# A change to a kernel

A Trainium2 kernel in raw Bass. Each change is traced through the code before it is run; then its result is given, and at the end why.

## The inputs

From the reference program:

~~~python
D_MODEL = 1024
BATCH = 1
SEQ = 1024
DEPTH = 1
DEC_BATCH = 8
DEC_SEQ = 4
PAST_LEN = 4096
PAGE_SIZE = 128
HEAD_DIM = 64
ATT_WIDTH = D_MODEL // 2
N_HEADS_A = ATT_WIDTH // HEAD_DIM
N_IDX_HEADS = 8
D_IDX = 64
IDX_ROPE = 32
ROPE_BASE = 10000.0
TOPK_MAX = 256
Q_BLOCK = 128
NUM_BUCKETS = 32
MAX_DISTANCE = 128
SSM_WIDTH = D_MODEL // 2
SSM_HEAD_DIM = 64
SSM_HEADS = SSM_WIDTH // SSM_HEAD_DIM
SSM_GROUPS = 2
D_STATE = 128
CONV_W = 4
CONV_CH = SSM_WIDTH + 2 * SSM_GROUPS * D_STATE
CHUNK = 128
MIX_WIDTH = ATT_WIDTH + SSM_WIDTH
EPS = 1e-6
SPLIT_WIDTHS = (ATT_WIDTH, ATT_WIDTH, ATT_WIDTH, ATT_WIDTH, N_IDX_HEADS * D_IDX, D_IDX, N_IDX_HEADS, SSM_WIDTH, CONV_CH, SSM_HEADS)
IN_COLS = sum(SPLIT_WIDTHS)
kernel_name = "hymba_dsa_ssd_sandwich_step"
_drawn_inputs = setup_inputs
def setup_inputs(seed: int = 0) -> dict:
    key = jax.random.key(seed)
    ks = jax.random.split(key, 20)
    f32 = jnp.float32
    n_pages = PAST_LEN // PAGE_SIZE
    n_pool = (5 * DEC_BATCH * n_pages + 3) // 4
    def nrm(k, shape, s):
        return jax.random.normal(k, shape, f32) * s
    dt0 = jnp.exp(jax.random.uniform(ks[12], (DEPTH, SSM_HEADS), f32, math.log(1e-3), math.log(1e-1)))
    return {
        "x_prompt": nrm(ks[0], (BATCH, SEQ, D_MODEL), 1.0),
        "x_sample": nrm(ks[1], (DEC_BATCH, DEC_SEQ, D_MODEL), 1.0),
        "cache_k": nrm(ks[2], (DEPTH, n_pool, PAGE_SIZE, N_HEADS_A, HEAD_DIM), 1.0),
        "cache_v": nrm(ks[3], (DEPTH, n_pool, PAGE_SIZE, N_HEADS_A, HEAD_DIM), 1.0),
        "cache_kidx": nrm(ks[4], (DEPTH, n_pool, PAGE_SIZE, D_IDX), 1.0),
        "state_ssm": nrm(ks[5], (DEPTH, DEC_BATCH, SSM_HEADS, SSM_HEAD_DIM, D_STATE), 0.5),
        "state_conv": nrm(ks[6], (DEPTH, DEC_BATCH, CONV_W - 1, CONV_CH), 1.0),
        "page_table": jax.random.permutation(ks[7], n_pool)[:DEC_BATCH * n_pages].reshape(DEC_BATCH, n_pages).astype(jnp.int32),
        "g_pre": 1.0 + nrm(ks[8], (DEPTH, D_MODEL), 0.05),
        "w_in": nrm(ks[9], (DEPTH, D_MODEL, IN_COLS), D_MODEL ** -0.5),
        "conv_w": nrm(ks[10], (DEPTH, CONV_W, CONV_CH), CONV_W ** -0.5),
        "conv_b": nrm(ks[11], (DEPTH, CONV_CH), 0.02),
        "dt_bias": dt0 + jnp.log(-jnp.expm1(-dt0)),
        "a_log": jnp.log(jax.random.uniform(ks[13], (DEPTH, SSM_HEADS), f32, 1.0, 16.0)),
        "d_skip": 1.0 + nrm(ks[14], (DEPTH, SSM_HEADS), 0.1),
        "g_ssm": 1.0 + nrm(ks[15], (DEPTH, SSM_WIDTH), 0.05),
        "w_out": nrm(ks[16], (DEPTH, MIX_WIDTH, D_MODEL), MIX_WIDTH ** -0.5),
        "g_post": 1.0 + nrm(ks[17], (DEPTH, D_MODEL), 0.05),
        "rel_bias": nrm(ks[18], (NUM_BUCKETS, N_HEADS_A), 0.5),
    }
def setup_inputs(seed=0):
    import zlib
    import numpy as np
    out = dict(_drawn_inputs(seed))
    spreads = {}
    factors = {}
    for name, (base, spread) in spreads.items():
        noise = np.random.default_rng([zlib.crc32(name.encode()), seed]).standard_normal(out[name].shape)
        drawn = base * np.exp(spread * noise) if base else spread * noise
        out[name] = __import__('jax').numpy.asarray(drawn.astype(out[name].dtype))
    for name, factor in factors.items():
        out[name] = (out[name] * factor).astype(out[name].dtype)
    return out
~~~

## The kernel

This version passes the check below. Parts that the changes do not touch are left out, as marked.

~~~python
from contextlib import ExitStack
import numpy as np
import concourse.bass as bass
from concourse import mybir
F32 = mybir.dt.float32
F16 = mybir.dt.float16
U32 = mybir.dt.uint32
I32 = mybir.dt.int32
ALU = mybir.AluOpType
ACT = mybir.ActivationFunctionType
X_AXIS = mybir.AxisListType.X
P = 128
D_MODEL = 1024
SEQ = 1024
BD, TD = 8, 4
NS = BD * TD
ROWS = SEQ + NS
NT = SEQ // P
PAST, PAGE = 4096, 128
NPAGE = PAST // PAGE
H, DH = 8, 64
# ... lines 22 to 24 left out
AW = H * DH
# ... lines 26 to 28 left out
KT = D_MODEL // P
# ... lines 30 to 35 left out
NG = 8
# ... lines 37 to 40 left out
def shape_constants():
# ... lines 42 to 74 left out
    for d in range(TD):
        s[f"dist{d}"] = (same & (t[None] - t[:, None] == d)).astype(f)
    r = np.arange(2 * P)
    s["rep"] = (np.arange(NS)[:, None] == (r // H)[None]).astype(f)
    c["small"] = np.concatenate([s[n] for n in SMALL], 1).astype(f)
    rr = np.arange(P)
# ... lines 81 to 87 stand in the diff
def small_at(name):
    at = 0
    for n, w in SMALL.items():
        if n == name:
            return at, at + w
        at += w
def build(nc, i, o):
    offs = [P * (n * (n + 1) // 2) for n in range(NT + 1)]
    proj = o["proj"]
    w_v = i["w_in"][0].rearrange("(k p) n -> p k n", p=P)
    zs = nc.dram_tensor("z_gate", [ROWS, 512], F32, kind="Internal").ap()
# ... lines 99 to 105 stand in the diff
    V = nc.vector
    with ExitStack() as ctx:
        def sb(name, shape, dt=F32):
            return ctx.enter_context(nc.sbuf_tensor(name, shape, dt))
# ... lines 110 to 114 left out
        XB = sb("XB", [P, 9 * 1024])
        R2 = sb("R2", [P, 8192])
        QIT = sb("QIT", [P, 4, SEQ])
        KIT = sb("KIT", [P, ROWS])
        SC = sb("scores", [P, offs[NT]])
        WK = sb("WK", [P, 4096])
        ident = sb("ident_sb", [P, P])
        upto = sb("upto_sb", [P, P])
        after = sb("after_sb", [P, P])
        negdiag = sb("negdiag_sb", [P, P])
        rope = sb("rope_sb", [P, NT + 1, 64])
# ... lines 126 to 132 stand in the diff
        QITS = sb("QITS", [P, BD, 32])
        pidx = sb("pidx", [P, 4], U32)
# ... lines 135 to 148 left out
        qblk = sb("qblk", [P, 4, NS, 2])
        kTs = sb("kTs", [P, 4, NS])
# ... lines 151 to 158 stand in the diff
        drow = sb("drow", [P, 3, H])
        dtf = sb("dtf", [P, NT + 1, H])
        Adt = sb("Adt", [P, NT + 1, H])
        ps = ctx.enter_context(nc.psum_tensor("ps", [P, 8, 512], F32))
# ... lines 163 to 167 left out
        X = [WK[:, 2048 * n:2048 * n + 576].rearrange("p (h d) -> p h d", d=DH) for n in range(2)]
# ... lines 169 to 177 left out
        SS = XB[0:NS, 4096:4096 + KEYS]
        kits = [R2[:, 4096 * n:4096 * n + 4096].rearrange("p (t g) -> p t g", g=P) for n in range(2)]
        srelu = [WK[:, 2048 + 512 * n:2560 + 512 * n] for n in range(2)]
        QITf = QIT[:, :, :].rearrange("p c r -> p (c r)")
# ... lines 182 to 206 left out
        G = [hTf[:, 512 * n:512 * n + 512] for n in range(NG)]
        qT = Wf[:, 0:4096].rearrange("p (c r) -> p c r", c=4)
        kT = [Wf[:, 4096:8192].rearrange("p (c r) -> p c r", c=4), hTf[:, 4096:8192].rearrange("p (c r) -> p c r", c=4)]
        vN = XB[:, 0:4096].rearrange("p (t n) -> p t n", t=NT)
        qnat = XB[:, 4096:8192].rearrange("p (t n) -> p t n", t=NT)
        knat = [XB[:, a + 512 * n:a + 512 * n + 512] for a in (2048, 4096) for n in range(4)]
        gate = XB[:, 4096:8192].rearrange("p (t n) -> p t n", t=NT)
        near = WK[:, 0:2048].rearrange("p (h k) -> p h k", h=H)
        nearrev, flip = R2[:, 0:2048].rearrange("p (h k) -> p h k", h=H), R2[:, 2048:2176]
        aout = [WK[:, 3072 + 512 * n:3584 + 512 * n] for n in range(2)]
        lg, Pr, PT, MB = ([R2[:, 2048 * a + 1024 * n:2048 * a + 1024 * n + 1024] for n in range(2)] for a in range(4))
# ... lines 218 to 223 stand in the diff
        Pback = QITf[:, 2880:3392]
        Pnew = QITf[0:NS, 3392:3648]
# ... lines 226 to 231 stand in the diff
        cw = ropef[:, 32:72].rearrange("p (c w) -> p c w", c=8)
        st2 = ropef[:, 72:162].rearrange("p (s t) -> p s t", s=5)
        EX = ropef[:, 162:354].rearrange("p (a t h) -> p a t h", a=3, h=H)
        EXs = ropef[0:NS, 354:370].rearrange("p (a h) -> p a h", a=2)
        ones = KIT[:, 896:1024]
        acc = [R2[:, 2048 + ROWS * n:2048 + ROWS * (n + 1)] for n in range(2)]
# ... lines 238 to 252 left out
        YG = SC[:, :].rearrange("p (t n) -> p t n", t=NT + 1)
# ... lines 254 to 262 left out
        Xds = QITf[0:NS, 2368:2880]
        CTm = QITf[:, 3392:3904].rearrange("p (g b q) -> p g b q", g=2, b=BD)
        X2s = KIT[0:NS, 0:512]
        AdtX = KIT[0:NS, 512:1024]
        BNm = WK[0:NS, 2048:4096].rearrange("p (b n) -> p b n", b=BD)
# ... lines 268 to 275 stand in the diff
        s_const = sem("s_const")
        s_x = [sem(f"s_x{t}") for t in range(NT + 1)]
# ... lines 278 to 317 left out
        for_names = ("gn gnc gnst tn vn qkt qke gsl mb lg ex T pt pv "
# ... lines 319 to 325 stand in the diff
        s_pt16 = sem("s_pt16")
# ... lines 327 to 342 left out
        AUNITS = [(n, h) for n in range(NT) for h in range(H)]
# ... lines 344 to 351 stand in the diff
        with nc.Block() as block:
            @block.sync
            def _(sp):
                loads = [(ident, i["ident"]), (upto, i["upto"]), (after, i["after"]), (negdiag, i["negdiag"]),
# ... lines 356 to 363 left out
                for dst, src in loads:
                    dst = dst if isinstance(dst, bass.AP) else dst[tuple(slice(None) for _ in src.shape)]
                    sp.dma_start(dst, src).then_inc(s_const, 16)
                for g in range(2):
                    src = i["page_table"][4 * g:4 * g + 4, :].rearrange("b (n o) -> (b n) o", o=1)
                    sp.dma_start(ptab[:, g:g + 1], src).then_inc(s_const, 16)
                for t in range(NT + 1):
                    src = i["x_prompt"][0, t * P:(t + 1) * P, :] if t < NT else i["x_sample"].rearrange("b t d -> (b t) d")
# ... lines 372 to 383 left out
                for g in range(2):
                    src = wis[g * 16:(g + 1) * 16, :].rearrange("r (h o) -> (r h) o", o=1)
# ... lines 386 to 440 left out
            def _(pool):
                for t in range(NT + 1):
                    pool.wait_ge(s_rope, 5 * (t + 1))
                    dst = o["kidx_prompt"][0, 0, t * P:(t + 1) * P, :] if t < NT else o["kidx_sample"][0].rearrange("b t d -> (b t) d")
# ... lines 445 to 463 left out
            def _(pe):
# ... lines 465 to 514 left out
                for u, (n, h) in enumerate(UNITS):
                    if u >= 4:
                        pe.wait_ge(s_relu, u - 3)
                    pair, L = 2 * (u % 4), (n + 1) * P
# ... lines 519 to 769 left out
            def _(dve):
                V.memset(stat[:, :], 1.0).then_inc(s_ini, 1)
                V.memset(bis[:, :, :], 1.0).then_inc(s_ini, 1)
                for par, (k_rows, q_rows) in enumerate(zip(KITh, QITSh)):
                    rws = slice(DH * (1 - par), DH * (1 - par) + DH)
# ... lines 775 to 809 left out
                V.tensor_copy(SC[:, 0:P], negdiag[:, :]).then_inc(S_["cm"], 1)
                V.memset(SC[:, P:2 * P], 0.0).then_inc(S_["cm"], 1)
                V.tensor_copy(SC[:, 2 * P:3 * P], negdiag[:, :]).then_inc(S_["cm"], 1)
                V.memset(qblk[:, :, :, :], 0.0).then_inc(S_["sqz"], 1)
                for d in range(TD):
                    V.tensor_tensor(relc[:, d, :], relc[:, d, :], relc[:, TD, :], ALU.subtract).then_inc(S_["rc"], 1)
# ... lines 816 to 837 left out
                for u, (n, h) in enumerate(UNITS):
                    L = (n + 1) * P
# ... lines 840 to 856 left out
                for u in range(4):
# ... lines 858 to 863 left out
                    for n in range(4 * u, 4 * u + 4):
                        _, par, tc = SUNITS[n]
                        a = 64 * (u % 2) + 32 * tc + par
                        dst = SS[:, 0:PAST].rearrange("q (g s) -> q s g", g=NPAGE)[:, a:a + 31:2, :]
                        src = ps[0:NS, 6 + n % 2, :].rearrange("q (s g) -> q s g", g=NPAGE)
# ... lines 869 to 888 left out
                with dve.Fori(0, 2) as j:
                    for q in range(16):
# ... lines 891 to 897 left out
                        for k, n in enumerate(BLOCKS):
                            L = (n + 1) * P
# ... lines 900 to 939 left out
                V.tensor_scalar(slot31[:, :], ps[:, 6, 15 * NS:16 * NS], -1.0, None, ALU.add).then_inc(S_["s31"], 1)
# ... lines 941 to 968 left out
                for ct in range(8):
# ... lines 970 to 973 left out
                    if ct < len(BLOCKS):
                        k, n = ct, BLOCKS[ct]
                        L = (n + 1) * P
# ... lines 977 to 995 left out
        S_ = {n: sem("a_" + n) for n in dict.fromkeys(for_names.split()) if n not in FIRST}
        s_G = [sem(f"s_G{n}") for n in range(NG)]
        with nc.Block() as block:
            @block.sync
            def _(sp):
                sp.dma_start(nearrev, bass.AP(gnr.tensor, 0, [[1, P], [384, H], [1, 2 * P]])).then_inc(S_["tn"], 16)
                sp.dma_start(flip, i["flip"]).then_inc(S_["tn"], 16)
                for n, src in enumerate(("dt_bias", "a_log", "d_skip")):
                    sp.dma_start(drow[:, n, :], i[src].to_broadcast([P, H])).then_inc(S_["dr"], 16)
                for dst, src in ((qs_nat, proj[0, SEQ:ROWS, :]), (ks_nat, proj[1, SEQ:ROWS, :]), (vs_nat, proj[2, SEQ:ROWS, :]),
                                 (gs_nat, proj[3, SEQ:ROWS, :])):
                    sp.dma_start(dst, src).then_inc(S_["sq0"], 16)
                sp.wait_ge(S_["qkt"], 8)
                sp.dma_start(vN, proj[2, 0:SEQ, :].rearrange("(t p) n -> p t n", p=P)).then_inc(S_["vn"], 16)
# ... lines 1010 to 1016 stand in the diff
                        sp.wait_ge(S_["kq"], 2 * (q - 1))
                    sp.dma_start(qbc[q % 2], proj[0, SEQ + q:SEQ + q + 1, :].to_broadcast([P, AW])).then_inc(S_[f"qb{q % 2}"], 16)
                    if q % H == 4 and q > H:
                        block_io(done)
                        done += 1
                for n in range(done, NT):
# ... lines 1023 to 1028 stand in the diff
                for n in range(NT):
                    if n >= 2:
# ... lines 1031 to 1033 left out
                sp.dma_start(zt[0][0:NS, :], zs[SEQ:ROWS, :]).then_inc(S_["z0"], 16)
                sp.wait_ge(S_["kq"], 128)
# ... lines 1036 to 1043 left out
                sp.dma_start(zt[1], i["g_ssm"].to_broadcast([P, 512])).then_inc(S_["gsl2"], 16)
                sp.dma_start(gpost, i["g_post"].to_broadcast([P, D_MODEL])).then_inc(S_["gpl"], 16)
                sp.wait_ge(S_["hfo"], 16)
                ys = o["y_sample"].rearrange("b t d -> (b t) d")
                def load_x(t):
                    src = i["x_prompt"][0, t * P:(t + 1) * P, :] if t < NT else i["x_sample"].rearrange("b t d -> (b t) d")
# ... lines 1050 to 1056 stand in the diff
                    sp.wait_ge(S_["ofb"], t + 1)
                    sp.dma_start(o["y_prompt"][0, t * P:(t + 1) * P, :], fin[t % 2]).then_inc(S_[f"oo{t % 2}"], 16)
# ... lines 1059 to 1061 left out
                sp.dma_start(ys, fin[0][0:NS, :]).then_inc(S_["oo0"], 16)
# ... lines 1063 to 1066 left out
            def _(pool):
# ... lines 1068 to 1076 left out
                for u, (n, h) in enumerate(AUNITS):
                    L, par = (n + 1) * P, u % 2
# ... lines 1079 to 1101 left out
            def _(pe):
# ... lines 1103 to 1120 left out
                for c in range(4):
                    dst = ps[0:NS, 5, 0:2 * P].rearrange("k (q h) -> k q h", h=H)[:, :, 2 * c:2 * c + 2]
# ... lines 1123 to 1138 left out
                pe.wait_ge(S_["exd"], 2)
                pe.wait_ge(S_["avs"], 1)
                pe.wait_ge(S_["sm"], 3)
                def att_qk(u):
                    n, h = AUNITS[u]
                    L = (n + 1) * P
                    if u >= 2:
                        pe.wait_ge(S_["lg"], 2 * (u - 1))
                    for c in range(0, L, 512):
                        w = min(512, L - c)
                        ins = pe.matmul(ps[:, 2 * (u % 2) + c // 512, 0:w], qT[:, h // 2, n * P:(n + 1) * P],
                                        kT[h % 2][:, h // 2, c:c + w], start=True, stop=True)
# ... lines 1151 to 1173 stand in the diff
                    for half in range(2):
                        col = (half * NS + q) * H
# ... lines 1176 to 1192 stand in the diff
                    elif step == AT_LOGITS:
                        pe.wait_ge(S_["LsT"], 1)
                        for grp in range(2):
                            for half in range(2):
                                ins = pe.transpose(ps[:, 7, grp * 256 + half * P:grp * 256 + half * P + P],
# ... lines 1198 to 1205 left out
                    elif step == AT_BACKNEW:
                        pe.wait_ge(S_["PBe"], 1)
                        for grp in range(2):
                            ins = pe.transpose(ps[0:NS, 7, grp * P:(grp + 1) * P], SMx[:, grp, 256:288], ident[:, :])
# ... lines 1210 to 1218 stand in the diff
                pe.wait_ge(S_["tne"], 2)
                for step in range(NA + 3):
                    if step < NA:
                        att_qk(step)
                    if 2 <= step <= NA + 1:
                        att_T(step - 2)
                    if step >= 3:
                        att_pv(step - 3)
# ... lines 1227 to 1232 stand in the diff
                        pe.wait_ge(S_[f"cl{n}"], 16)
                    if n:
                        pe.wait_ge(S_["xTe"], 2 * n)
                    for c in range(4):
                        pe.transpose(ps[:, 6, c * P:(c + 1) * P], cv[:, c, c0:c0 + P], ident[:, :])
# ... lines 1238 to 1320 left out
                for c in range(4):
                    ins = pe.transpose(ps[:, 6, c * NS:(c + 1) * NS], YG[0:NS, NT, c * P:(c + 1) * P], ident[0:NS, 0:NS])
                ins.then_inc(S_["mts"], 1)
                pe.wait_ge(S_["mte"], 1)
# ... lines 1325 to 1351 stand in the diff
            @block.scalar
            def _(act):
                act.wait_ge(S_["tnm"], 1)
                for a in range(2):
                    nc.scalar.copy(near[:, 4 * a:4 * a + 4, :].rearrange("p h k -> p (h k)"),
                                   ps[:, 2 * a:2 * a + 2, :].rearrange("p a k -> p (a k)")).then_inc(S_["tne"], 1)
                for m in range(8):
                    act.wait_ge(S_["qkt"], m + 1)
                    for par in range(2):
                        rws = slice(DH * par, DH * par + DH)
                        nc.scalar.copy(kT[par][rws, :, m * P:(m + 1) * P],
                                       ps[rws, 4 + 2 * (m % 2), :].rearrange("p (c r) -> p c r", c=4)).then_inc(S_["qke"], 1)
# ... lines 1364 to 1372 left out
                nc.scalar.copy(kTs[:, :, :], ps[:, 7, 4 * NS:8 * NS].rearrange("p (c q) -> p c q", c=4)).then_inc(S_["sqe"], 1)
                nc.scalar.activation(gTs[:, :, :], ps[:, 7, 8 * NS:12 * NS].rearrange("p (c q) -> p c q", c=4), ACT.Silu).then_inc(S_["avs"], 1)
                act.wait_ge(S_["exm"], 1)
                nc.scalar.activation(EX.rearrange("p a t h -> p (a t h)"), ps[:, 6, 0:192], ACT.Exp).then_inc(S_["exd"], 1)
                nc.scalar.activation(EXs.rearrange("p a h -> p (a h)"), ps[0:NS, 6, 192:192 + 2 * H], ACT.Exp).then_inc(S_["exd"], 1)
                def soft(u):
                    n, h = AUNITS[u]
                    L = (n + 1) * P
# ... lines 1381 to 1393 stand in the diff
                        act.wait_ge(S_["smx"], 2)
                        for grp in range(2):
                            nc.scalar.activation(SMx[:, grp, :], SMx[:, grp, :], ACT.Exp, bias=smst[:, 1, grp:grp + 1],
                                                 accum_out=smst[:, 2, grp:grp + 1]).then_inc(S_["sme"], 1)
                    elif step == AT_BACK:
                        act.wait_ge(S_["PB"], 1)
                        nc.scalar.copy(Pback, ps[:, 7, :]).then_inc(S_["PBe"], 1)
# ... lines 1401 to 1406 stand in the diff
                for n in range(NT):
# ... lines 1408 to 1412 left out
                    nc.scalar.copy(xN[n % 2], ps[:, 6, :]).then_inc(S_["xTe"], 1)
                    nc.scalar.copy(BN[n % 2], ps[:, 2, 256:512]).then_inc(S_["xTe"], 1)
# ... lines 1415 to 1426 left out
                nc.scalar.copy(xNs, ps[0:NS, 6, :]).then_inc(S_["sc2"], 1)
                nc.scalar.copy(BNs, ps[0:NS, 2, 256:512]).then_inc(S_["sc2"], 1)
                nc.scalar.activation(segEs.rearrange("p h l -> p (h l)"), ps[0:NS, 1, 0:H * NS], ACT.Exp).then_inc(S_["sc2"], 1)
                nc.scalar.activation(cdP[:, :, :].rearrange("p j b -> p (j b)"), ps[:, 1, 256:256 + 4 * BD], ACT.Exp).then_inc(S_["cde"], 1)
                act.wait_ge(S_["stz"], 1)
                for n in range(NT + 1):
                    m = rows(n)
                    act.wait_ge(S_["yg"], n + 1)
                    nc.scalar.activation(segE[n % 2].rearrange("p h l -> p (h l)")[0:m, 0:512], YG[0:m, n, :], ACT.Square,
                                         accum_out=st2[0:m, 0, n:n + 1]).then_inc(S_["sq2"], 1)
                    act.wait_ge(S_["sq2"], n + 1)
                act.wait_ge(S_["rt2"], 2)
# ... lines 1439 to 1454 stand in the diff
                    nc.scalar.activation(fin[t % 2][0:m, :], ps[0:m, pair:pair + 2, :].rearrange("p a b -> p (a b)"), ACT.Square,
                                         accum_out=st2[0:m, 0, NT + 1 + t:NT + 2 + t]).then_inc(S_["osq"], 1)
# ... lines 1457 to 1459 left out
            def _(dve):
                hb = [P, NT + 1, H]
                for par in range(2):
                    V.memset(kT[par][DH * (1 - par):DH * (1 - par) + DH], 0.0).then_inc(S_["kz"], 1)
                V.memset(st2, 1.0).then_inc(S_["stz"], 1)
# ... lines 1465 to 1481 left out
                for d in range(TD):
                    dst = nb3 if d == 0 else nt3
# ... lines 1484 to 1494 left out
                for grp in range(2):
                    V.tensor_tensor(SMx[:, grp, 256:288], ps[:, 5, 256 + NS * grp:256 + NS * grp + NS], msk[:, grp, 0:NS], ALU.add).then_inc(S_["sm"], 1)
                def key_logits(q):
                    dve.wait_ge(S_[f"qb{q % 2}"], 16 * (q // 2 + 1))
                    if q:
                        dve.wait_ge(S_["Lr"], 2 * q)
                    for half in range(2):
                        n = 2 * q + half
                        dve.wait_ge(s_G[n % NG], 16 * (n // NG + 1))
                        V.tensor_tensor(prod[half], G[n % NG], qbc[q % 2], ALU.mult).then_inc(S_["kq"], 1)
                    for half in range(2):
# ... lines 1506 to 1516 stand in the diff
                                dve.wait_ge(S_["sm"], 5)
                            V.tensor_scalar(fmask, iota[:, :], msk[:, grp, NS:NS + 1], NEG, ALU.is_ge, ALU.mult).then_inc(S_["sm"], 1)
                            dve.wait_ge(S_["sm"], 4 + 2 * grp)
                            dve.wait_ge(S_["LT"], 1)
                            V.tensor_tensor(SMx[:, grp, 0:256], ps[:, 7, 256 * grp:256 * grp + 256], fmask, ALU.add).then_inc(S_["sm"], 1)
                        dve.wait_ge(S_["sm"], 7)
                        V.tensor_reduce(smst[:, 0, :], SMx, X_AXIS, ALU.max).then_inc(S_["smx"], 1)
                        dve.wait_ge(S_["smx"], 1)
                        V.tensor_scalar(smst[:, 1, :], smst[:, 0, :], -1.0, None, ALU.mult).then_inc(S_["smx"], 1)
                    elif step == AT_NORM:
                        dve.wait_ge(S_["sme"], 2)
                        V.reciprocal(smst[:, 3, :], smst[:, 2, :]).then_inc(S_["smr"], 1)
                        dve.wait_ge(S_["smr"], 1)
                        for grp in range(2):
# ... lines 1531 to 1545 stand in the diff
                        n, h = AUNITS[u]
                        L = (n + 1) * P
                        dve.wait_ge(S_["qk"], u + 1)
                        dve.wait_ge(S_["mb"], u + 1)
                        if u >= 2:
                            dve.wait_ge(S_["ex"], u - 1)
                        src = ps[:, 2 * (u % 2):2 * (u % 2) + 2, :].rearrange("p a b -> p (a b)")[:, 0:L]
# ... lines 1553 to 1556 left out
                        if u < NS:
                            q = u
# ... lines 1559 to 1574 stand in the diff
                        key_logits(step)
                    sample_part(step)
                def bc(v, m, w):
                    return v.rearrange("p (h o) -> p h o", o=1).to_broadcast([m, H, w])
                def hd(v):
                    return v.rearrange("p (h d) -> p h d", h=H)
                def seg_rhs(n):
                    if n:
                        dve.wait_ge(S_["seg"], n)
# ... lines 1584 to 1595 stand in the diff
                        seg_rhs(n + 1)
                    dve.wait_ge(S_["xTe"], 2 * n + 2)
                    if n >= 2:
                        dve.wait_ge(S_["st"], n - 1)
                    V.tensor_tensor(CBm[par], ps[:, 2, 0:256].rearrange("p (g l) -> p g l", g=2), upto[:, None, :].to_broadcast([P, 2, P]), ALU.mult).then_inc(S_["CBe"], 1)
# ... lines 1601 to 1688 left out
                for n in range(NT + 1):
                    m = rows(n)
                    V.scalar_tensor_tensor(YG[0:m, n, :], YG[0:m, n, :], st2[0:m, 4, n:n + 1], zt[1][0:m, :], ALU.mult, ALU.mult).then_inc(S_["gs2"], 1)
                def mix_evac(t):
# ... lines 1693 to 1699 stand in the diff
                    m, pair = rows(t), 2 + 2 * (t % 3)
                    if t + 1 < NT:
                        mix_evac(t + 1)
# ... lines 1703 to 1708 left out
                    V.tensor_tensor(fin[t % 2][0:m, :], fin[t % 2][0:m, :], xres[t % 4][0:m, :], ALU.add).then_inc(S_["ofb"], 1)
# ... lines 1710 to 1723 left out
    ins = {n[3:]: nc.dram_tensor(n, a.shape, mybir.dt.from_np(a.dtype), kind="ExternalInput").ap() for n, a in arrays.items()}
# ... lines 1725 to 1733 left out
~~~

## The check

Each version is built for the chip and then run in the instruction-level simulator with its race detector on. The run must end, and the outputs must be finite and agree with the reference within bounds. A version can fail by a data race, a semaphore race, a deadlock, NaN or inf, wrong values, a read of memory that it has not written, or a refusal by the build. The simulator fills memory that was never written with NaN and refuses most reads of bytes that still belong to an earlier tile.

## Change 1, to the kernel above

~~~diff
--- before.py
+++ after.py
@@ -81,7 +81,7 @@
     rb, rt = rr // 32, rr % 32 // H
     c["wselmask"] = np.stack([((4 * g + rb)[:, None] == b[None]) & (rt[:, None] == t[None]) for g in range(2)], 1).astype(f).reshape(P, 64)
     c["iota"] = np.tile(np.arange(256, dtype=f)[None], (P, 1))
-    c["iotap"] = np.concatenate([k[:, None], k[:, None] // 16 == np.arange(8)[None]], 1).astype(f)
+    c["iotap"] = np.concatenate([k[:, None], k[:, None] // 16 == np.arange(8)[None], k[:, None] % H == np.arange(H)[None]], 1).astype(f)
     return c
 SMALL = {"upto_s": NS, "after_s": NS, "all_s": NS, "newcausal": TD, "negother": NS, "bsel": BD,
          "dist0": NS, "dist1": NS, "dist2": NS, "dist3": NS, "rep": 2 * P}
@@ -99,7 +99,7 @@
     xbcs = nc.dram_tensor("xbc_t", [CONV_CH, ROWS], F32, kind="Internal").ap()
     slots = nc.dram_tensor("slot_rows", [NS, TOPK], U32, kind="Internal").ap()
     gnr = nc.dram_tensor("near_bias", [H, 384], F32, kind="Internal").ap()
-    atts = nc.dram_tensor("gated_attention", [SEQ, AW], F32, kind="Internal").ap()
+    atts = nc.dram_tensor("gated_attention_t", [AW, SEQ], F32, kind="Internal").ap().rearrange("(c p) r -> p c r", p=P)
     ckrows = i["cache_k"][0].rearrange("n s h d -> (n s) (h d)")
     cvrows = i["cache_v"][0].rearrange("n s h d -> (n s) (h d)")
     wis = nc.dram_tensor("wi_sample", [NS, H], F32, kind="Internal").ap()
@@ -126,7 +126,7 @@
         small = sb("small_sb", [NS, sum(SMALL.values())])
         wselmask = sb("wselmask_sb", [P, 2, NS])
         iota = sb("iota_sb", [P, 256])
-        iotap = sb("iotap_sb", [P, 9])
+        iotap = sb("iotap_sb", [P, 9 + H])
         stat = sb("stat", [P, 64])
         WI = sb("WI", [P, NT + 1, H])
         KD = sb("KD", [P, 2, 2, DH])
@@ -151,8 +151,7 @@
         gTs = sb("gTs", [P, 4, NS])
         mixTs = sb("mix_ts", [P, 8, NS])
         relc = sb("relc", [NS, TD + 1, H])
-        rs = sb("rs", [P, 2, H])
-        rr = sb("rr", [P, H])
+        rs = sb("rs", [P, 2, 2])
         nmx = sb("nmx", [P, 2, 2])
         smst = sb("smst", [P, 8, 2])
         msk = sb("msk", [P, 2, NS + 1])
@@ -218,6 +217,9 @@
         qbc = [QITf[:, 512 * n:512 * n + 512] for n in range(2)]
         prod = [XB[:, 8192 + 512 * n:8704 + 512 * n] for n in range(2)]
         OHn = [QITf[:, 1024 + 256 * n:1280 + 256 * n] for n in range(2)]
+        strip = [XB[:, 8192 + 248 * n:8440 + 248 * n] for n in range(4)]
+        own = QITf[:, 1536:2048]
+        own2 = QITf[:, 2048:2304].rearrange("p (g c d) -> p g c d", g=2, c=2)
         Lsb = QITf[:, 1536:2048]
         Lnew = QITf[0:NS, 2048:2304]
         SMx = QITf[:, 2304:2880].rearrange("p (g s) -> p g s", g=2)
@@ -226,6 +228,7 @@
         nbias = QITf[0:NS, 3648:3904]
         nb2 = QITf[0:NS, 3904:4096]
         fmask = KIT[:, 0:256]
+        gateT = KIT[:, 256:768]
         qs_nat, ks_nat, vs_nat, gs_nat = (KIT[0:NS, 256:768], *(WK[0:NS, 2048 + 512 * n:2560 + 512 * n] for n in range(3)))
         ropef = rope[:, :, :].rearrange("p t c -> p (t c)")
         cdP = ropef[:, 0:32].rearrange("p (j b) -> p j b", j=4)
@@ -268,8 +271,9 @@
         yts = QITf[0:NS, 2880:3392]
         hfin = ST
         wo = hTf[:, 0:8192].rearrange("p (k n) -> p k n", k=KT)
-        mixT, fin = ([R2[:, 2048 * a + 1024 * n:2048 * a + 1024 * n + 1024] for n in range(2)] for a in (2, 3))
-        attn = XB[:, 0:4096].rearrange("p (t n) -> p t n", t=NT)
+        ssmT = [R2[:, 4096 + 512 * n:4608 + 512 * n] for n in range(2)]
+        fin = [R2[:, 6144 + 1024 * n:7168 + 1024 * n] for n in range(2)]
+        attT = XB[:, 0:4096].rearrange("p (c r) -> p c r", c=4)
         xres = [XB[:, 4096 + 1024 * n:5120 + 1024 * n] for n in range(4)]
         gpost = QITf[:, 0:1024]
         before = nc.snapshot_sems()
@@ -319,7 +323,7 @@
                      "attr ao ao_st0 ao_st1 qk far sq0 sqT sqe sqz oh31 kq lnew lne nbi Ls LsT LT sm smx sme smr smn PB PBe "
                      "ctm cl0 cl1 cl2 dr ed dt1 adt exm seg segx sgr xT xTe CBe M Xd Y yo z0 z1 dsk yg stt "
                      "hl hT hTe sy1 sy2 sg1 sg2 sc1 sc2 sc3 fst fin_ hfo cdp cde nsp nse nso gs2 sq2 rt2 nw2 gsl2 wol mxl0 mxl1 xrl0 xrl1 xrl2 xrl3 mT mTA mTB op osq ort oo0 oo1 gpl mts mte os ofa ofb st "
-                     "stz kz tne tnm gl exd qb0 qb1 LTn Lr avs rc s31 cm")
+                     "stz kz nz rc2 zz zc ov o2 oT tne tnm gl exd qb0 qb1 LTn Lr avs rc s31 cm")
         FIRST = "gn gnc gnst sqz rc cdp cm s31 cwl cwT cwe scl sce cc cvA tl tle tlo qn kn0 kn1 pqkt pqke".split()
         S_ = {n: sem("a_" + n) for n in FIRST}
         s_pt = sem("s_pt")
@@ -344,8 +348,23 @@
         NA = len(AUNITS)
         PFILLS = [0]
         for n, h in AUNITS:
-            PFILLS.append(PFILLS[-1] + (n + 4) // 4)
+            PFILLS.append(PFILLS[-1] + (n + 4) // 4 + (h == 2))
         AT_LOGITS, AT_MAX, AT_NORM, AT_BACK, AT_BACKNEW, AT_NEW = NS, NS + 2, NS + 3, NS + 4, NS + 5, NS + 6
+        ACT_BLOCKS = 4
+        def prob_evac(engine, copy, v):
+            n, h = AUNITS[v]
+            if v >= 2:
+                engine.wait_ge(S_["pv"], v - 1)
+            for f in range(PFILLS[v + 1] - PFILLS[v]):
+                w = min(4, n + 1 - 4 * f) * P
+                bank = 4 + 2 * ((PFILLS[v] + f) % 2)
+                engine.wait_ge(S_["T"], PFILLS[v] + f + 1)
+                if 4 * f > n:
+                    if n:
+                        engine.wait_ge(S_["ao"], n)
+                    copy(gateT, ps[:, bank, :]).then_inc(S_["pt"], 1)
+                else:
+                    copy(PT[v % 2][:, 512 * f:512 * f + w], ps[:, bank, 0:w]).then_inc(S_["pt"], 1)
         XBANKS = ((0, 1, 2), (3, 4, 7))
         XCOLS = ((0, 512), (512, 512), (SEQ, NS))
         SUNITS = [(u, par, tc) for u in range(4) for par in range(2) for tc in range(2)]
@@ -1010,7 +1029,7 @@
                 sp.dma_start(gate, proj[3, 0:SEQ, :].rearrange("(t p) n -> p t n", p=P)).then_inc(S_["gl"], 16)
                 def block_io(n):
                     sp.wait_ge(S_["ao"], n + 1)
-                    sp.dma_start(atts[n * P:(n + 1) * P, :], aout[n % 2]).then_inc(S_[f"ao_st{n % 2}"], 16)
+                    sp.dma_start(atts[:, :, n * P:(n + 1) * P], aout[n % 2].rearrange("p (c q) -> p c q", c=4)).then_inc(S_[f"ao_st{n % 2}"], 16)
                 done = 0
                 for q in range(NS):
                     if q >= 2:
@@ -1023,6 +1042,8 @@
                     block_io(n)
                 cv_rows = xbcs.rearrange("(c p) r -> p c r", p=P)
                 for n, (dst, a, b) in enumerate(((cv[:, :, 0:P], 0, P), (cv[:, :, P:SEQ], P, SEQ), (cvs, SEQ, ROWS))):
+                    if n == 2:
+                        sp.wait_ge(S_["kq"], 4 * NS)
                     sp.dma_start(dst, cv_rows[:, :, a:b]).then_inc(S_[f"cl{n}"], 16)
                 for b in range(BD):
                     sp.dma_start(H0N[:, b], i["state_ssm"][0, b].rearrange("h p n -> (h p) n").rearrange("(j p) n -> p j n", p=P)).then_inc(S_["hl"], 16)
@@ -1050,7 +1071,7 @@
                     sp.dma_start(xres[t % 4][0:rows(t), :], src).then_inc(S_[f"xrl{t % 4}"], 16)
                 sp.wait_ge(S_["sy1"], 1)
                 for half in range(2):
-                    sp.dma_start(attn[:, 4 * half:4 * half + 4, :], atts[512 * half:512 * half + 512, :].rearrange("(t p) n -> p t n", p=P)).then_inc(S_[f"mxl{half}"], 16)
+                    sp.dma_start(attT[:, :, 512 * half:512 * half + 512], atts[:, :, 512 * half:512 * half + 512]).then_inc(S_[f"mxl{half}"], 16)
                 for t in range(4):
                     load_x(t)
                 for t in range(NT):
@@ -1151,23 +1172,27 @@
                     ins.then_inc(S_["qk"], 1)
                 def att_T(u):
                     n, h = AUNITS[u]
-                    pe.wait_ge(S_["ex"], u + 1)
-                    for f in range((n + 4) // 4):
+                    pe.wait_ge(S_["nz"], u + 1)
+                    for f in range(PFILLS[u + 1] - PFILLS[u]):
                         fill = PFILLS[u] + f
                         if fill >= 2:
                             pe.wait_ge(S_["pt"], fill - 1)
                         bank = 4 + 2 * (fill % 2)
+                        if 4 * f > n:
+                            pe.wait_ge(S_["gsl"], 1)
+                            for c in range(4):
+                                ins = pe.transpose(ps[:, bank, c * P:(c + 1) * P], gate[:, n, c * P:(c + 1) * P], ident[:, :])
                         for k in range(4 * f, min(4 * f + 4, n + 1)):
                             ins = pe.transpose(ps[:, bank, (k % 4) * P:(k % 4 + 1) * P], Pr[u % 2][:, k * P:(k + 1) * P], ident[:, :])
                         ins.then_inc(S_["T"], 1)
                 def att_pv(u):
                     n, h = AUNITS[u]
-                    pe.wait_ge(S_["pt"], PFILLS[u + 1])
+                    pe.wait_ge(S_["pt"], PFILLS[u] + (n + 4) // 4)
                     if h == 0 and n:
-                        pe.wait_ge(S_["attr"], 2 * n)
+                        pe.wait_ge(S_["ao"], n)
                     for k in range(n + 1):
-                        ins = pe.matmul(ps[:, 5, DH * h:DH * h + DH], PT[u % 2][:, k * P:(k + 1) * P], vN[:, k, DH * h:DH * h + DH],
-                                        start=(k == 0), stop=(k == n))
+                        ins = pe.matmul(ps[DH * (h % 2):DH * (h % 2) + DH, 5, P * (h // 2):P * (h // 2) + P], vN[:, k, DH * h:DH * h + DH],
+                                        PT[u % 2][:, k * P:(k + 1) * P], start=(k == 0), stop=(k == n))
                     ins.then_inc(S_["pv"], 1)
                 def page_bias(q):
                     pe.wait_ge(S_["oh31"], q + 1)
@@ -1176,17 +1201,20 @@
                         ins = pe.matmul(ps[:, 7, col:col + H], OHn[q % 2][:, half * P:(half + 1) * P], pbias[:, H * (q % TD):H * (q % TD) + H],
                                         start=True, stop=True)
                     ins.then_inc(S_["Ls"], 1)
+                def new_values(grp):
+                    if grp:
+                        pe.wait_ge(S_["ov"], 1)
+                    pe.matmul(ps[:, 7, :], Pnew[:, grp * P:(grp + 1) * P], vs_nat, start=True, stop=False, skip_group_check=True)
                 def values(q):
+                    if q == NS // 2:
+                        new_values(1)
+                    at = 120 - H * (q % (NS // 2))
+                    pe.wait_ge(S_["zc"], 2 * q + 2)
                     for half in range(2):
                         n = 2 * NS + 2 * q + half
                         pe.wait_ge(s_G[n % NG], 16 * (n // NG + 1))
-                    for c in range(4):
-                        dst = ps[:, 7, (c * NS + q) * 2:(c * NS + q) * 2 + 2]
-                        for half in range(2):
-                            ins = pe.matmul(dst, G[(2 * NS + 2 * q + half) % NG][:, c * P:(c + 1) * P],
-                                            Pback[:, half * 256 + q * H + 2 * c:half * 256 + q * H + 2 * c + 2],
-                                            start=False, stop=(half == 1), skip_group_check=True)
-                    ins.then_inc(S_["kq"], 2)
+                        ins = pe.matmul(ps[:, 7, :], strip[n % 4][:, at:at + P], G[n % NG], start=False, stop=(half == 1), skip_group_check=True)
+                        ins.then_inc(S_["kq"], 1)
                 def sample_part(step):
                     if step < NS:
                         page_bias(step)
@@ -1210,9 +1238,7 @@
                         ins.then_inc(S_["PB"], 1)
                     elif step == AT_NEW:
                         pe.wait_ge(S_["PBe"], 2)
-                        for c in range(4):
-                            pe.matmul(ps[:, 7, 2 * c * NS:2 * (c + 1) * NS], vs_nat[:, c * P:(c + 1) * P],
-                                      Pnew.rearrange("k (q h) -> k q h", h=H)[:, :, 2 * c:2 * c + 2], start=(c == 0), stop=False, skip_group_check=True)
+                        new_values(0)
                     elif step > AT_NEW:
                         values(step - AT_NEW - 1)
                 pe.wait_ge(S_["vn"], 16)
@@ -1227,6 +1253,10 @@
                     sample_part(step)
                 for q in range(NA + 3 - AT_NEW - 1, NS):
                     values(q)
+                pe.wait_ge(S_["o2"], 4)
+                for grp in range(2):
+                    ins = pe.transpose(ps[:, 7, grp * P:(grp + 1) * P], own2[:, grp].rearrange("p c d -> p (c d)"), ident[:, :])
+                ins.then_inc(S_["oT"], 1)
                 def chunk_a(n):
                     c0 = n * P
                     if n < 2:
@@ -1325,27 +1355,27 @@
                 pe.wait_ge(S_["wol"], 16)
                 pe.wait_ge(S_["nse"], 4 * BD)
                 pe.wait_ge(S_["sy2"], 1)
-                def mix_T(t):
-                    pe.wait_ge(S_[f"mxl{t // 4}"], 16)
-                    if t:
-                        pe.wait_ge(S_["mTA"], t)
-                        pe.wait_ge(S_["mTB"], t)
-                    for k in range(KT):
-                        src = attn[:, t, k * P:(k + 1) * P] if k < 4 else YG[:, t, (k - 4) * P:(k - 3) * P]
-                        ins = pe.transpose(ps[:, k // 4, (k % 4) * P:(k % 4 + 1) * P], src, ident[:, :])
+                def ssm_transposes(t):
+                    if t >= 2:
+                        pe.wait_ge(S_["mTB"], t - 1)
+                    for k in range(4):
+                        ins = pe.transpose(ps[:, t % 2, k * P:(k + 1) * P], YG[:, t, k * P:(k + 1) * P], ident[:, :])
                     ins.then_inc(S_["mT"], 1)
-                mix_T(0)
+                ssm_transposes(0)
                 for t in range(NT + 1):
                     m, pair = rows(t), 2 + 2 * (t % 3)
                     if t + 1 < NT:
-                        mix_T(t + 1)
+                        ssm_transposes(t + 1)
                     if t < NT:
-                        pe.wait_ge(S_["mTA"], t + 1)
                         pe.wait_ge(S_["mTB"], t + 1)
+                        pe.wait_ge(S_[f"mxl{t // 4}"], 16)
                     if t >= 3:
                         pe.wait_ge(S_["ofa"], t - 2)
                     for k in range(KT):
-                        lhsT = mixT[t % 2][:, k * P:(k + 1) * P] if t < NT else mixTs[:, k, :]
+                        if t == NT:
+                            lhsT = mixTs[:, k, :]
+                        else:
+                            lhsT = attT[:, k, t * P:(t + 1) * P] if k < 4 else ssmT[t % 2][:, (k - 4) * P:(k - 3) * P]
                         for a in range(2):
                             ins = pe.matmul(ps[0:m, pair + a, :], lhsT, wo[:, k, 512 * a:512 * a + 512], start=(k == 0), stop=(k == KT - 1))
                     ins.then_inc(S_["op"], 1)
@@ -1381,13 +1411,27 @@
                     act.wait_ge(S_["lg"], 2 * u + 2)
                     if u >= 2:
                         act.wait_ge(S_["T"], PFILLS[u - 1])
-                    if h == 0 and n >= 2:
-                        act.wait_ge(S_["attr"], 2 * (n - 1))
                     nc.scalar.activation(Pr[u % 2][:, 0:L], lg[u % 2][:, 0:L], ACT.Exp, bias=nmx[:, u % 2, 1:2],
-                                         accum_out=rs[:, n % 2, h:h + 1]).then_inc(S_["ex"], 1)
+                                         accum_out=rs[:, u % 2, 0:1]).then_inc(S_["ex"], 1)
+                def fill_strips(q):
+                    if q == 0:
+                        act.wait_ge(S_["zz"], 1)
+                        act.wait_ge(S_["PBe"], 1)
+                    if q >= 2:
+                        act.wait_ge(S_["kq"], 2 * NS + 2 * (q - 1))
+                    for half in range(2):
+                        nc.scalar.copy(strip[(2 * q + half) % 4][:, 120:128], Pback[:, half * 256 + q * H:half * 256 + q * H + H]).then_inc(S_["zc"], 1)
+                def normalise(u):
+                    L = (AUNITS[u][0] + 1) * P
+                    act.wait_ge(S_["rc2"], u + 1)
+                    nc.scalar.mul(Pr[u % 2][:, 0:L], Pr[u % 2][:, 0:L], rs[:, u % 2, 1:2]).then_inc(S_["nz"], 1)
                 for step in range(NA):
                     soft(step)
-                    if step == H - 1:
+                    if step:
+                        normalise(step - 1)
+                    if step >= 2 and AUNITS[step - 2][0] < ACT_BLOCKS:
+                        prob_evac(act, nc.scalar.copy, step - 2)
+                    if step == 2:
                         act.wait_ge(S_["gl"], 16)
                         nc.scalar.activation(gate, gate, ACT.Silu).then_inc(S_["gsl"], 1)
                     if step == AT_MAX:
@@ -1401,6 +1445,11 @@
                     elif step == AT_BACKNEW:
                         act.wait_ge(S_["PB"], 2)
                         nc.scalar.copy(Pnew, ps[0:NS, 7, 0:256]).then_inc(S_["PBe"], 1)
+                    if step >= AT_NEW:
+                        fill_strips(step - AT_NEW)
+                normalise(NA - 1)
+                for q in range(NA - AT_NEW, NS):
+                    fill_strips(q)
                 def carried_evac(b):
                     act.wait_ge(S_["hT"], b + 1)
                     nc.scalar.copy(H0T[:, b, :], ps[:, 7, :]).then_inc(S_["hTe"], 1)
@@ -1439,16 +1488,8 @@
                 nc.scalar.activation(st2[:, 3, 0:NT + 1], st2[:, 2, 0:NT + 1], ACT.Sqrt).then_inc(S_["rt2"], 1)
                 act.wait_ge(S_["mts"], 1)
                 nc.scalar.copy(mixTs[:, 4:8, :], ps[:, 6, 0:4 * NS].rearrange("p (c q) -> p c q", c=4)).then_inc(S_["mte"], 1)
-                def mix_evac(t):
-                    act.wait_ge(S_["mT"], t + 1)
-                    if t >= 2:
-                        act.wait_ge(S_["op"], t - 1)
-                    nc.scalar.copy(mixT[t % 2][:, 0:512], ps[:, 0, :]).then_inc(S_["mTA"], 1)
-                mix_evac(0)
                 for t in range(NT + 1):
                     m, pair = rows(t), 2 + 2 * (t % 3)
-                    if t + 1 < NT:
-                        mix_evac(t + 1)
                     act.wait_ge(S_["op"], t + 1)
                     if t >= 2:
                         act.wait_ge(S_[f"oo{t % 2}"], 16 * (t // 2))
@@ -1506,11 +1547,23 @@
                         dve.wait_ge(S_["kq"], 2 * q + half + 1)
                         col = (half * NS + q) * H
                         V.tensor_reduce(Lsb[:, col:col + H], prod[half].rearrange("p (h d) -> p h d", h=H), X_AXIS, ALU.add).then_inc(S_["Lr"], 1)
+                def own_columns(grp):
+                    dve.wait_ge(S_["kq"], 2 * NS + NS * (grp + 1))
+                    if grp:
+                        dve.wait_ge(S_["o2"], 2)
+                    V.tensor_tensor(own.rearrange("p (h d) -> p h d", h=H), ps[:, 7, :].rearrange("p (h d) -> p h d", h=H),
+                                    iotap[:, 9:9 + H].rearrange("p (h o) -> p h o", o=1).to_broadcast([P, H, DH]), ALU.mult).then_inc(S_["ov"], 1)
+                    dve.wait_ge(S_["ov"], grp + 1)
+                    for c in range(2):
+                        V.tensor_reduce(own2[:, grp, c, :], own.rearrange("p (h d) -> p d h", h=H), X_AXIS, ALU.add).then_inc(S_["o2"], 1)
                 def sample_part(step):
+                    if step == AT_NEW + 1 + NS // 2:
+                        own_columns(0)
                     if step == AT_LOGITS:
                         dve.wait_ge(S_["Lr"], 2 * NS)
                         dve.wait_ge(S_["Ls"], NS)
                         V.scalar_tensor_tensor(Lsb, Lsb, float(DH) ** -0.5, ps[:, 7, :], ALU.mult, ALU.add).then_inc(S_["LsT"], 1)
+                        V.memset(XB[:, 8192:8192 + 4 * 248], 0.0).then_inc(S_["zz"], 1)
                     elif step == AT_MAX:
                         for grp in range(2):
                             if grp:
@@ -1531,15 +1584,13 @@
                             V.tensor_scalar(SMx[:, grp, :], SMx[:, grp, :], smst[:, 3, grp:grp + 1], None, ALU.mult).then_inc(S_["smn"], 1)
                 def finish_block(n):
                     dve.wait_ge(S_["pv"], 8 * (n + 1))
-                    V.reciprocal(rr[:, :], rs[:, n % 2, :]).then_inc(S_["attr"], 1)
-                    dve.wait_ge(S_["attr"], 2 * n + 1)
+                    dve.wait_ge(S_["pt"], PFILLS[H * n + 3])
                     if n >= 2:
                         dve.wait_ge(S_[f"ao_st{n % 2}"], 16 * (n // 2))
-                    V.tensor_tensor(aout[n % 2].rearrange("p (h d) -> p h d", h=H), ps[:, 5, :].rearrange("p (h d) -> p h d", h=H),
-                                    rr[:, :].rearrange("p (h o) -> p h o", o=1).to_broadcast([P, H, DH]), ALU.mult).then_inc(S_["attr"], 1)
-                    dve.wait_ge(S_["attr"], 2 * n + 2)
-                    dve.wait_ge(S_["gsl"], 1)
-                    V.tensor_tensor(aout[n % 2], aout[n % 2], gate[:, n, :], ALU.mult).then_inc(S_["ao"], 1)
+                    V.tensor_tensor(aout[n % 2], ps[:, 5, :], gateT, ALU.mult).then_inc(S_["ao"], 1)
+                def invert_sum(u):
+                    dve.wait_ge(S_["ex"], u + 1)
+                    V.reciprocal(rs[:, u % 2, 1:2], rs[:, u % 2, 0:1]).then_inc(S_["rc2"], 1)
                 for step in range(NA + 3):
                     u = step
                     if u < NA:
@@ -1559,16 +1610,10 @@
                             if q >= 2:
                                 dve.wait_ge(S_["Ls"], q - 1)
                             V.tensor_scalar(OHn[q % 2], iota[:, :], slot31[:, q:q + 1], None, ALU.is_equal).then_inc(S_["oh31"], 1)
-                    if 2 <= step <= NA + 1:
-                        v = step - 2
-                        n, h = AUNITS[v]
-                        if v >= 2:
-                            dve.wait_ge(S_["pv"], v - 1)
-                        for f in range((n + 4) // 4):
-                            w = min(4, n + 1 - 4 * f) * P
-                            dve.wait_ge(S_["T"], PFILLS[v] + f + 1)
-                            bank = 4 + 2 * ((PFILLS[v] + f) % 2)
-                            V.tensor_copy(PT[v % 2][:, 512 * f:512 * f + w], ps[:, bank, 0:w]).then_inc(S_["pt"], 1)
+                    if 1 <= step <= NA:
+                        invert_sum(step - 1)
+                    if 2 <= step <= NA + 1 and AUNITS[step - 2][0] >= ACT_BLOCKS:
+                        prob_evac(dve, V.tensor_copy, step - 2)
                     if step >= 3 and AUNITS[step - 3][1] == H - 1:
                         finish_block(AUNITS[step - 3][0])
                     if step < NS:
@@ -1584,12 +1629,14 @@
                     V.tensor_tensor(segR, bc(Adt[:, n, :], P, P), upto[:, None, :].to_broadcast([P, H, P]), ALU.mult).then_inc(S_["sgr"], 1)
                 dve.wait_ge(S_["adt"], 2)
                 dve.wait_ge(S_["exd"], 2)
+                own_columns(1)
                 seg_rhs(0)
-                dve.wait_ge(S_["kq"], 128)
+                dve.wait_ge(S_["avs"], 1)
+                dve.wait_ge(S_["oT"], 1)
                 for b in range(2):
-                    r = 64 * b
-                    src = ps[r:r + 64, 7, 0:8 * NS].rearrange("p (c q b) -> p c q b", c=4, b=2)[:, :, :, b]
-                    V.tensor_tensor(mixTs[r:r + 64, 0:4, :], src, gTs[r:r + 64, :, :], ALU.mult).then_inc(S_["avs"], 1)
+                    rws = slice(64 * b, 64 * b + 64)
+                    src = ps[rws, 7, 0:256].rearrange("p (q c b) -> p c q b", c=4, b=2)[:, :, :, b]
+                    V.tensor_tensor(mixTs[rws, 0:4, :], src, gTs[rws, :, :], ALU.mult).then_inc(S_["avs"], 1)
                 for n in range(NT):
                     par = n % 2
                     if n + 1 < NT:
@@ -1693,7 +1740,7 @@
                     dve.wait_ge(S_["mT"], t + 1)
                     if t >= 2:
                         dve.wait_ge(S_["op"], t - 1)
-                    V.tensor_copy(mixT[t % 2][:, 512:1024], ps[:, 1, :]).then_inc(S_["mTB"], 1)
+                    V.tensor_copy(ssmT[t % 2], ps[:, t % 2, :]).then_inc(S_["mTB"], 1)
                 mix_evac(0)
                 dve.wait_ge(S_["gpl"], 16)
                 for t in range(NT + 1):
~~~

### Trace

1. The diff in order.
 - `iotap` grows by 8 columns of `k % H == h`, and `iotap_sb` becomes 17 wide. `atts` becomes transposed, `[AW, SEQ]`.
 - `rs` becomes `[P,2,2]` and `rr` goes. New aliases: `strip` (XB 8192..9184), `own` (QITf 1536..2048), `own2` (2048..2304), `gateT` (KIT 256..768), `ssmT`, `attT`.
 - New semaphores include nz, rc2, zz, zc, ov, o2 and oT. PFILLS gains a fill at h==2. `prob_evac` is called by ACT for blocks below 4 and by DVE after that, both incrementing pt.
 - SP: transposed stores and loads, and a kq wait before `cvs`.
 - PE: `att_T` waits on nz and adds gate transposes; `att_pv` swaps its operands; `values` uses strips; transposes of `own2`; `ssm_transposes`.
 - ACT: `fill_strips`, `normalise`, an earlier gate Silu; the tail `mix_evac` goes.
 - DVE: `own_columns`, a memset of the strips, a shorter `finish_block`, `invert_sum`, a new `mixTs` source.

2. Layout of the new attention output. `att_pv` has lhsT `vN` [128 keys, 64] and rhs PT [128 keys, 128 queries], so it writes 64 rows at partition 64*(h%2) and columns 128*(h//2) of bank 5. Feature 128c+64b+d belongs to head 2c+b. The gate transpose of chunk c gives the same rows and columns, and `atts` uses `(c p) r -> p c r`. Heads of equal parity have disjoint columns and run one after another; the other parity lies in other quadrants. The layout agrees.

3. Can `normalise` or `rs` lose a value? `soft(u)` writes `rs[:,u%2,0:1]`, `invert_sum(u)` waits `ex` u+1, `normalise(u)` waits `rc2` u+1, and `att_T(u)` waits `nz` u+1. Reuse by `soft(u)` waits `T` to PFILLS[u-1], hence `att_T(u-2)`, hence nz and rc2 of u-2. That chain closes both slots.

4. Sample values. The strip is zero except at 120..128. With `at = 120 - 8*(q%16)`, q=0 puts its 8 columns at rows 0..7, q=7 at 56..63 and q=15 at 120..127; the highest end is 120+128=248, the strip width. `iotap[:,9+h]` keeps row k's own head k%8. `own2` duplicates the 64 sums for c=0,1, and its transpose gives (c d) rows by (q h) columns, read as `(q c b)`. The mapping is right.

5. Do the kq counts fit? Key logits contribute 64. Values q=0..15 contribute 32, so `own_columns(0)` waits 96. PE's `new_values(1)` waits `ov` 1 before restarting bank 7. The second group brings kq to 128, which `own_columns(1)` awaits. `fill_strips(q)` waits 64+2(q-1), so values(q-2) has read that slot; q=2 waits 66 and q=31 waits 124. `zc` 2q+2 and `zz` cover the fills and the zeros. The memset follows `Lr` 64, so `prod` is dead by then.

6. Is there a cycle? DVE's `own_columns(0)` is at step 55, and PE's values(15) is at step 54. PE's values(16) at step 55 waits for ov, after PE has already issued `att_qk(55)` and `att_T(53)`, which DVE needs earlier in step 55. ACT `fill_strips(q)` at step 38+q needs values(q-2), at PE step 37+q. No cycle shows.

7. `gateT` overlaps `qs_nat`. The first gate copy is v=2 at ACT step 4, after the sample transposes that the ACT stream had to await earlier on PE. Later copies wait `ao` n, so `finish_block(n-1)` has read the old gate. The read in `finish_block(n)` waits pt to PFILLS[8n+3]. That holds only if pt counts fills in order.

8. Does pt count fills in order now that two engines increment it? Blocks 0 to 3 have 8 fills plus one each, 9 per block, so PFILLS[32]=36. Unit 31 (n=3, h=7) is fill 35, bank 6, copied by ACT. Unit 32 (n=4, h=0) is fills 36 (bank 4) and 37 (bank 6), copied by DVE.

9. PE at step 34 runs `att_T(32)`. It waits `nz` 33. ACT's step 33 issues `soft(33)`, `normalise(32)`, then `prob_evac(act, ..., 31)`, so nz 33 arrives before the copy of fill 35. Fill 36 waits `pt >= fill - 1` = 35, meaning fills 0..34 only. PE transposes fill 36 and raises T to 37.

10. Does DVE's copy of fill 36 follow ACT's copy of fill 35? DVE's `prob_evac` for v=32 waits `pv` 31, that is units up to 30, and `T` 37. Its earlier work in step 34 waits `qk` 35, `mb` 35, `ex` 33 and, in `invert_sum(33)`, `ex` 34. `soft(33)` gives ex 34 and precedes ACT's copy of fill 35. `soft(34)`, the first ex increment after that copy, is not awaited until DVE step 35. The pool's mb lines are left out; the printed DVE, ACT and PE lines order nothing here.

11. So with pt at 35, ACT's copy of fill 35 and DVE's copy of fill 36 are both free, and either may raise pt to 36. PE's next wait, for fill 37, is `pt >= 36`: it means to prove that bank 6 has been read by ACT, yet DVE's increment alone meets it. PE could then overwrite bank 6 under ACT's read. `att_pv(31)`, waiting `PFILLS[31] + 1` = 36, could likewise read `PT[1]` before ACT has written it. The engines are unsynchronised except through semaphores, as the Trainium skill's architecture overview states, so a usually earlier ACT start is no guarantee.

12. Do other shared counters behave likewise? avs is raised by ACT and then DVE, but DVE now has `dve.wait_ge(S_["avs"], 1)` first. kq passes from DVE to PE through the logits chain. Only pt lacks a handover.

13. Tail: `ssm_transposes(t)` waits `mTB` t-1 for banks t%2, the `ssmT` slots wait `op` t-1, and `attT` waits mxl. These close.

14. Forecast: the values look right and no cycle appears. The handover of pt from ACT to DVE at fill 36 leaves a wait of 36 that two unordered increments can meet. A conflict on bank 6 or `PT[1]` would be its consequence on an unlucky schedule; the ambiguous semaphore exists on every schedule, so a semaphore race is expected first.

Verdict before the run: it fails with a semaphore race (chance of passing: 12 in 100).

### Result

The version failed with a semaphore race.

~~~text
SemaphoreRace: DVE (I-8272) increments semaphore 109:a_pt from 36 to 37 and is not ordered after PE (I-5413)'s wait for it >= 36, which can be met by Activation (I-7139) (incremented it to 36) and also by this update: on hardware the wait may pass after either.
~~~

## Trying a fix

Step 11 found it. Activation's increment to 36 is fill 35's copy; DVE's 36 to 37 is fill 36's. PE's wait is `pt >= 36`. DVE must see all 36 ACT increments before its first; one wait before unit 32's `prob_evac` supplies that.

~~~diff
--- before.py
+++ after.py
@@ -1614,4 +1614,6 @@
                         invert_sum(step - 1)
                     if 2 <= step <= NA + 1 and AUNITS[step - 2][0] >= ACT_BLOCKS:
+                        if step - 2 == H * ACT_BLOCKS:
+                            dve.wait_ge(S_["pt"], PFILLS[H * ACT_BLOCKS])
                         prob_evac(dve, V.tensor_copy, step - 2)
                     if step >= 3 and AUNITS[step - 3][1] == H - 1:
~~~

The wait puts every DVE increment of `pt` after ACT's 36, so PE's waits count an ordered sequence. ACT's last copy needs `T` 36 and `pv` 30, from PE steps 33 and 32, and nothing DVE does at step 34, so no cycle arises. The main risk is a hidden overlap of `own2`, `strip` or `gateT` with aliases on left-out lines. Chance of passing: 77 in 100.

The patched version passed the check.

The run confirms that the handover wait removes the race without a deadlock; the patched version was not run on a chip. It cures the fault by making DVE's copy of fill 36 wait for ACT's copy of fill 35. "DVE must see all 36 ACT increments" is too strong: separate counts, or ordering DVE's increment after PE's waits, would also do. The feared alias overlap, a guess at left-out lines, did not show.

## Why change 1 failed

The rule comes from how a wait for at least a count works: here, where every increment of `pt` is 1, an increment that the wait did not count is safe only when it is ordered after the wait, or after the increments that the wait counted. Before the change DVE alone raised `pt`, and its strict FIFO order gave the second of these for every wait on it.

A chip could be harmed: PE might write bank 6 while ACT reads it, which the Trainium skill's PSUM page calls a collision with wrong data, or read `PT[1]` early. Not run.

The trace in hindsight. Steps 8 to 11 decided it, and their numbers hold: `PFILLS[31]` = 35, `PFILLS[32]` = 36, and waits of 36 in both `att_T(32)` and `att_pv(31)`. The message does not say which of the two it caught; the one in `att_T(32)`, issued first, is likely.

Step 7's claim that the first gate copy follows the sample transposes rests on left-out ACT waits, and step 10 says itself that the pool's `mb` lines are not printed. The message confirms that DVE's increment is not ordered after PE's wait, which either increment can meet.

The patched version keeps the strips, the swapped `att_pv` operands, `kq` and the early gate Silu, and it passes. That settles the doubts of steps 2 to 7, 12 and 13 as far as the check goes. No second fault showed.

To carry over. When work whose completions are counted on one semaphore is split between engines, take each wait and each increment that it does not count, and check that the increment is ordered after the wait or after the increments that the wait counts; otherwise the wait may no longer prove which work finished.
